# A change to a kernel

A Trainium2 kernel in raw Bass. Each change is traced through the code before it is run; then its result is given, and at the end why.

## The inputs

From the reference program:

~~~python
D_MODEL = 1024
BATCH = 1
SEQ = 512
DEPTH = 2
GRID_W = 64
CTX_LEN = 256
POOL_W = 256
POOL_WINDOWS = (2, 4, 8, 16)
POOL_GROUP = POOL_W // len(POOL_WINDOWS)
CONV_W = 256
CONV_K = 31
DIFF_W = 256
DIFF_HEADS = 4
DIFF_DH = DIFF_W // (2 * DIFF_HEADS)
NA_W = 256
NA_HEADS = 4
NA_DH = NA_W // NA_HEADS
NA_ROWS = 8
NA_COLS = 16
D_MIX = POOL_W + CONV_W + DIFF_W + NA_W
D_FF = 2816
N_MOD = 9
ROPE_BASE = 10000.0
EPS = 1e-6
LN_EPS = 1e-5
Q_BLOCK = 128
NEG_INF = -1e30
OFF_POOL = 0
OFF_CONV = OFF_POOL + POOL_W
OFF_DIFF = OFF_CONV + 2 * CONV_W
OFF_NA = OFF_DIFF + 3 * DIFF_W
D_IN = OFF_NA + 3 * NA_W
kernel_name = "hybrid_parallel_mixer_dit_block"
_drawn_inputs = setup_inputs
def setup_inputs(seed: int = 0) -> dict:
    key = jax.random.key(seed)
    ks = jax.random.split(key, 23)
    nrm = lambda k, shape, s: jax.random.normal(k, shape, jnp.float32) * s
    L, D = DEPTH, D_MODEL
    return {
        'x': nrm(ks[0], (BATCH, SEQ, D), 1.0),
        'c': nrm(ks[1], (BATCH, D), 1.0),
        'ctx': nrm(ks[2], (BATCH, CTX_LEN, D), 1.0),
        'c_ctx': nrm(ks[3], (D,), 1.0),
        'w_mod': nrm(ks[4], (L, D, N_MOD * D), 0.5 * D ** -0.5),
        'b_mod': nrm(ks[5], (L, N_MOD * D), 0.02),
        'g_norm': 1.0 + nrm(ks[6], (L, 3, D), 0.1),
        'ffn_in': nrm(ks[7], (L, 2, D, 2 * D_FF), D ** -0.5),
        'ffn_out': nrm(ks[8], (L, 2, D_FF, D), D_FF ** -0.5),
        'w_in': nrm(ks[9], (L, D, D_IN), D ** -0.5),
        'w_out': nrm(ks[10], (L, D_MIX, D), D_MIX ** -0.5),
        'pool_w': nrm(ks[11], (L, len(POOL_WINDOWS), POOL_GROUP, POOL_GROUP), POOL_GROUP ** -0.5),
        'pool_scale': 1.0 + nrm(ks[12], (L, POOL_W), 0.1),
        'conv_dw': nrm(ks[13], (L, CONV_K, CONV_W), CONV_K ** -0.5),
        'conv_dw_b': nrm(ks[14], (L, CONV_W), 0.02),
        'conv_ln_g': 1.0 + nrm(ks[15], (L, CONV_W), 0.1),
        'conv_ln_b': nrm(ks[16], (L, CONV_W), 0.02),
        'conv_pw': nrm(ks[17], (L, CONV_W, CONV_W), CONV_W ** -0.5),
        'conv_pw_b': nrm(ks[18], (L, CONV_W), 0.02),
        'diff_lambda': nrm(ks[19], (L, 4, DIFF_DH), 0.1),
        'diff_subln_g': 1.0 + nrm(ks[20], (L, 2 * DIFF_DH), 0.1),
        'na_rpb': nrm(ks[21], (L, NA_HEADS, 2 * NA_ROWS - 1, 2 * NA_COLS - 1), 0.1),
        'g_final': 1.0 + nrm(ks[22], (D,), 0.1),
    }
def setup_inputs(seed=0):
    import zlib
    import numpy as np
    out = dict(_drawn_inputs(seed))
    spreads = {}
    factors = {'pool_scale': 2.944,
     'conv_dw_b': 8.0,
     'conv_ln_g': 3.703,
     'conv_ln_b': 23.158,
     'conv_pw_b': 8.0,
     'diff_lambda': 5.851,
     'diff_subln_g': 3.66,
     'na_rpb': 45.157}
    for name, (base, spread) in spreads.items():
        noise = np.random.default_rng([zlib.crc32(name.encode()), seed]).standard_normal(out[name].shape)
        drawn = base * np.exp(spread * noise) if base else spread * noise
        out[name] = jnp.asarray(drawn.astype(out[name].dtype))
    for name, factor in factors.items():
        out[name] = (out[name] * factor).astype(out[name].dtype)
    return out
~~~

## The kernel

This version passes the check below. Parts that the changes do not touch are left out, as marked.

~~~python
import math
import numpy as np
import concourse.bass as bass
from concourse import mybir
F32 = mybir.dt.float32
F32R = mybir.dt.float32r
ALU = mybir.AluOpType
ACT = mybir.ActivationFunctionType
AX_X = mybir.AxisListType.X
P = 128
D = 1024
LAYERS = 2
LAT = 512
CTX = 256
TOK = LAT + CTX
DC = D // P
# ... lines 17 to 19 left out
N_MOD = 9
# ... lines 21 to 30 left out
DH = 64
DIFF_DH = 32
# ... lines 33 to 59 left out
        self.name, self.layer, self.half, self.group = name, layer, half, group
        self.pairs, self.kc, self.tokens, self.first = pairs, kc, tokens, first
        self.next_kc = 0
        self.after_norm = name == "mix_in" or name == "up" and group == 0
def plan_phases():
    out, unit = [], 0
    def add(name, layer, half, group, pairs, kc, tokens):
# ... lines 67 to 72 left out
    for layer in range(LAYERS):
        last = layer == LAYERS - 1
        for half in range(2):
# ... lines 76 to 83 left out
PHASES = plan_phases()
# ... lines 85 to 154 left out
class Tally:
    def __init__(self, engine, sems):
        self.engine, self.sems, self.n = engine, sems, {}
    def wait(self, name, more=1):
        self.n[name] = self.n.get(name, 0) + more
        self.engine.wait_ge(self.sems[name], self.n[name])
    def skip(self, name, more=1):
        self.n[name] = self.n.get(name, 0) + more
# ... lines 163 to 165 left out
def trunk(nc, xT, cond, w_mod, b_mod, gains, g_final, w_up, w_down, w_in, w_out, pool_w, conv_pw,
          conv_vec, conv_taps, lam_in, subln, rpb, consts, rope, pool_inv, masks, out):
    sems = {name: nc.alloc_semaphore(name) for name in SEMAPHORES}
    cursor = [((nc.sbuf_base + 31) // 32) * 32]
    def place(name, shape, dtype=F32, at=None):
        size = 4 * int(np.prod(shape[1:]))
        at = (at + 31) // 32 * 32 if at is not None else None
        if at is None:
            at = cursor[0]
            cursor[0] = at + (size + 31) // 32 * 32
        return nc.alloc_sbuf_tensor_at(name, shape, dtype, offset=at)
# ... lines 177 to 189 left out
    mod_vec = place("mod_vec", [P, 2, LAYERS * N_MOD * DC])
# ... lines 191 to 195 left out
    scale1 = place("scale1", [P, 2, DC])
    gates = place("gates", [P, 2, DC])
    eps_t = place("eps_t", [P, 2])
# ... lines 199 to 209 left out
    nmax = place("nmax", [P, 4])
    esum = place("esum", [P, 4])
# ... lines 212 to 217 stand in the diff
    sq = [place(f"sq{s}", [P, TOK]) for s in range(2)]
# ... lines 219 to 224 stand in the diff
    pool_sb = place("pool_sb", [P, WC, P], at=at_ssq + 4 * WC * W)
    at_y = cursor[0]
    y_hi = place("y_hi", [P, DC, TOK], F32R)
    y_lo = place("y_lo", [P, DC, TOK], F32R)
# ... lines 229 to 235 left out
    first_rows = [place(f"first_rows{i}", [P, 2 * MOD_COLS], at=at_y + c * 4 * TOK) for i, c in enumerate((DC - 1, 2 * DC - 1))]
# ... lines 237 to 261 left out
    ps = nc.alloc_psum_tensor("ps", [P, 8 * 512], F32)
# ... lines 263 to 265 left out
    roots = [turn[:, 0:LAT // 4], turn[:, LAT // 4:LAT // 2]]
    spread = [turn[:, LAT:2 * LAT], turn[:, LAT // 2:LAT]]
# ... lines 268 to 275 left out
    def halves(tokens):
        return ((0, LAT, 0), (LAT, TOK, 1)) if tokens == TOK else ((0, LAT // 2, 0), (LAT // 2, LAT, 0))
# ... lines 278 to 295 left out
    def mod_chunk(layer, i):
        return (layer * N_MOD + i) * DC
# ... lines 298 to 313 left out
    with nc.Block() as block:
        @block.sync
        def _(sp):
# ... lines 317 to 328 left out
            def stack_heads(layer):
                scored = scores_before(layer)
                per_head = diff_scores(layer) // HEADS
                for h in range(HEADS):
# ... lines 333 to 343 left out
                    for s in range(2):
                        c = h // 2
                        rows = slice(DIFF_DH * ((2 * h + s) % 4), DIFF_DH * ((2 * h + s) % 4) + DIFF_DH)
# ... lines 347 to 388 left out
        def _(pool):
# ... lines 390 to 412 left out
            def mixer(layer, mods_before):
                pool.wait_ge(sems["mod_step"], MOD_STEPS * (mods_before - MOD_FIRST))
                pool.dma_start(rope_t[:, :, :], rope).then_inc(sems["rope_tables"], 16)
                pool.wait_ge(sems["norm_sum"], 2 * (2 + 3 * layer))
# ... lines 417 to 422 left out
                pool.wait_ge(sems["y_lo"], y_count(layer, 1))
# ... lines 424 to 426 left out
                def step(instruction):
# ... lines 428 to 431 left out
                for c, inv in enumerate((act_buf, hid_buf)):
# ... lines 433 to 440 left out
                    if c == 0:
                        step(pool.tensor_tensor(pool_a[DH:P, 1:n - 1], pool_b[DH:P, 0:n - 2], pool_b[DH:P, 2:n], ALU.add))
                        halves = (pool_b, pool_a)
                    else:
# ... lines 445 to 447 left out
                        halves = (pool_b, pool_a)
                    for g, buf in enumerate(halves):
                        rows = slice(DH * g, DH * g + DH)
# ... lines 451 to 461 left out
                def mask_band(h, row):
# ... lines 463 to 465 left out
                    pool.tensor_tensor(bands[h][:, :, :], bands[h][:, :, :], m,
                                       (ALU.mult, ALU.add)[row]).then_inc(sems[("band_step", "band_ready")[row]], 1)
# ... lines 468 to 473 left out
                def qk_low(n_split, c):
                    pool.wait_ge(sems["qk_hi"], 4 * layer + n_split + 1)
                    w = TOK if c >= WC or layer < LAYERS - 1 else LAT
                    pool.tensor_tensor(qk_lo[:, c, 0:w], z[:, DIFF_Q + c, 0:w], qk_hi[c][:, 0:w].bitcast(F32),
                                       ALU.subtract).then_inc(sems["qk_lo"], 1)
                pool.wait_ge(sems["rope_done"], layer + 1)
                load_band(HEADS - 1)
                for k, (kind, h, tiles, ctx, last) in enumerate(attention_steps(layer < LAYERS - 1)):
# ... lines 482 to 490 left out
                    e = (k % 2) * 2 + 1
                    t.wait("sums_inverted")
# ... lines 493 to 508 stand in the diff
            for n_phase, (p, (b0, n)) in enumerate(zip(PHASES, MOD_PLAN)):
                if p.name == "mix_in":
# ... lines 511 to 515 left out
                    with loop(pool, b0, b0 + n) as b:
                        fetch_mod(b)
                if p.name == "mix_out" or p.name == "down" and p.group == 1:
# ... lines 519 to 526 stand in the diff
            def split_hi(p, i, s, ahead):
                kc = ahead
                if not kc:
# ... lines 530 to 532 left out
                act.activation(w_hi[s][:, 0:kc, :], raw[s][:, 0:kc, :], ACT.Copy).then_inc(sems["split_hi"], 1)
            def square(src, s, tokens, wait_buffer):
                if wait_buffer is not None:
                    act.wait_ge(sems["sum_squares"], wait_buffer)
                act.activation(sq[s][:, 0:tokens], src, ACT.Square).then_inc(sems["square"], 1)
            def root(tokens, half):
# ... lines 539 to 567 stand in the diff
            def first_copy(j):
                t.wait("first_sum")
                if j >= 2:
                    act.wait_ge(sems["first_turn"], j - 1)
# ... lines 572 to 593 stand in the diff
            t.wait("const_rows", 3)
            t.wait("cond_silu")
            act.wait_ge(sems["first_pad"], 14)
            act.activation(cact_pad[:, :, 0:2], cact[:, :, :].rearrange("p t k -> p k t"), ACT.Copy).then_inc(sems["first_pad"], 1)
# ... lines 598 to 600 left out
            ssq_made[0] += DC - 1
            for s in range(2):
# ... lines 603 to 611 stand in the diff
                n = p.tokens
                h0 = hidden[0]
                pair0 = p.first // 2
                def body(i, ahead):
                    act.wait_ge(sems["unit_done"], 2 * i + (p.first + 1))
                    act.activation(like_unit(act_buf[:, 0:n], n, is_flat(p, i)), of_unit(0, n, is_flat(p, i)), ACT.Silu).then_inc(sems["slot_free0"], 1)
                    split_hi(p, i, 0, ahead)
                    split_hi(p, i, 1, ahead)
                    act.wait_ge(sems["slot_free1"], i + (pair0 + 1))
                    act.activation(h_hi[:, i, 0:n], hid_buf[:, 0:n], ACT.Copy).then_inc(sems["hidden_hi"], 1)
                act.wait_ge(sems["y_lo"], y_made[0])
                for a, b, _ in segments(p, mods):
                    if b - a == 1:
                        body(a, p.kc if b < p.pairs else p.next_kc)
# ... lines 626 to 629 left out
            def down(p, mods, squares):
                n = p.tokens
                pair0 = p.first // 2
                s0 = ssq_made[0]
                def body(i, ahead):
                    for s in range(2):
                        split_hi(p, i, s, ahead)
                        if squares:
                            act.wait_ge(sems[slot_free[s]], i + (pair0 + 1))
                            start = isinstance(i, int) and i == 0
                            square(x[:, 2 * i + s, 0:n], s, n, None if start else 2 * i + (s0 + s - 1))
                for a, b, _ in segments(p, mods):
# ... lines 642 to 645 left out
                    else:
                        with loop(act, a, b) as i:
                            body(i, p.kc)
            def down_last(p, norm):
                i, s0 = p.pairs - 1, ssq_made[0]
                (a0, b0, _), (a1, b1, _) = halves(p.tokens)
                for s in range(2):
                    t.wait("updated")
                    act.wait_ge(sems["sum_squares"], s0 + 2 * i + s - 1)
                    act.activation(sq[s][:, a0:b0], x[:, 2 * i + s, a0:b0], ACT.Square).then_inc(sems["square"], 1)
                root(p.tokens, 0)
                def second_square(s):
                    act.wait_ge(sems[slot_free[s]], p.first // 2 + i + 1)
                    act.activation(sq[s][:, a1:b1], x[:, 2 * i + s, a1:b1], ACT.Square).then_inc(sems["square"], 1)
                split_hi(p, i, 0, p.next_kc)
# ... lines 661 to 667 stand in the diff
                    if m < 2:
                        second_square(m)
# ... lines 670 to 679 stand in the diff
                def body(i, tokens, func, ahead):
                    for s in range(2):
# ... lines 682 to 685 left out
                for a, b, tokens in z_segments(p.layer):
                    func = ACT.Sigmoid if a == CONV_G // 2 else ACT.Copy
                    if b - a == 1:
                        body(a, tokens, func, p.kc if b < p.pairs else p.next_kc)
                    else:
                        with loop(act, a, b) as i:
                            body(i, tokens, func, p.kc)
            def mixer(layer):
# ... lines 694 to 697 left out
                def copy_values(k):
                    act.wait_ge(sems["v_turned"], layer * (TOK // P) + k + 1)
                    act.activation(v_sb[:, k, :], turn[:, 0:512], ACT.Copy).then_inc(sems["v_ready0"], 1)
                def qk_hi_part(c):
                    w = TOK if c >= WC else n
                    act.activation(qk_hi[c][:, 0:w], z[:, DIFF_Q + c, 0:w], ACT.Copy).then_inc(sems["qk_hi"], 1)
                def conv_squares():
                    act.wait_ge(sems["pool_d"], WC * (layer + 1))
                    for c in range(WC):
                        t.wait("conv_cent")
                        act.activation((act_buf, hid_buf)[c][:, 0:n], sq[c][:, 0:n], ACT.Square).then_inc(sems["conv_sq"], 1)
                def conv_root_and_pool():
                    t.wait("conv_var")
                    act.activation(rquad[:, 0:n // 4], outs[:, 0:n // 4], ACT.Sqrt, bias=eps_t[:, 1:2], scale=1.0 / W).then_inc(sems["conv_sqrt"], 1)
                    for c in range(WC):
                        t.wait("pool_mm")
                        act.activation(z[:, POOL_U + c, 0:n], (turn, outs)[c][:, 0:n], ACT.Identity,
                                       scale=cvecs[:, layer, 4, c:c + 1]).then_inc(sems["pool_out"], 1)
                def conv_silu():
                    for c in range(WC):
                        t.wait("conv_norm")
                        act.activation(sq[c][:, 0:n], sq[c][:, 0:n], ACT.Silu, bias=cvecs[:, layer, 2, c:c + 1],
                                       scale=cvecs[:, layer, 1, c:c + 1]).then_inc(sems["conv_act"], 1)
                def conv_bias(c):
                    t.wait("conv_pw")
                    act.activation(z[:, 2 * c, 0:n], outs[:, 0:n], ACT.Identity,
                                   bias=cvecs[:, layer, 3, c:c + 1]).then_inc(sems["conv_out"], 1)
# ... lines 725 to 739 left out
                def exponentials(k, s):
                    kind, h, tiles, ctx, _ = steps[k]
# ... lines 742 to 816 left out
                    act.activation(y_hi[:, m, 0:n], mixed[m][:, 0:n], ACT.Copy).then_inc(sems["y_hi"], 1)
# ... lines 818 to 832 left out
        def _(dve):
            t = Tally(dve, sems)
            y_made, ssq_made, squares_made, hidden = [0], [0], [0], [0]
            def split_lo(p, i, s, ahead):
                kc = ahead
# ... lines 838 to 858 left out
            def mod_quarters(b):
                dve.wait_ge(sems["mod_turned"], b - (MOD_FIRST - 1))
                dve.tensor_reduce(mod_quads[:, :], mod_turn[:, :, :].rearrange("p t (n q) -> p (t n) q", q=QUAD), AX_X,
                                  ALU.add).then_inc(sems["mod_quads"], 1)
            def mod_finish(b):
                dve.wait_ge(sems["mod_sum"], b - (MOD_FIRST - 1))
                dve.tensor_tensor(mod_diag[:, :, :], mod_ps.rearrange("p (n a) -> p n a", a=P // QUAD),
                                  quad_of[:, :].rearrange("p (n a) -> p n a", n=1).to_broadcast([P, 4, P // QUAD]),
                                  ALU.mult).then_inc(sems["mod_diagonal"], 1)
                dve.wait_ge(sems["mod_diagonal"], 2 * b - (2 * MOD_FIRST - 1))
                dve.tensor_reduce(mod_out[:, :], mod_diag[:, :, :], AX_X, ALU.add).then_inc(sems["mod_diagonal"], 1)
                dve.wait_ge(sems["mod_diagonal"], 2 * b - (2 * MOD_FIRST - 2))
                dve.tensor_tensor(mod_vec[:, :, bass.ds(2 * b, 2)], mod_out[:, :].rearrange("p (t c) -> p t c", t=2),
                                  mod_bias[:, :, bass.ds(2 * b, 2)].to_broadcast([P, 2, 2]),
                                  ALU.add).then_inc(sems["mod_vec"], 1)
            def add_squares(m_first, s, tokens, made):
                if m_first:
                    dve.tensor_copy(ssq[:, 0:tokens], sq[s][:, 0:tokens]).then_inc(sems["sum_squares"], 1)
                else:
                    dve.wait_ge(sems["sum_squares"], made)
                    dve.tensor_tensor(ssq[:, 0:tokens], ssq[:, 0:tokens], sq[s][:, 0:tokens], ALU.add).then_inc(sems["sum_squares"], 1)
            def invert_root(tokens, half):
# ... lines 881 to 887 stand in the diff
                mods_ready(layer, 3 * norm + 1)
                a = mod_chunk(layer, 3 * norm + 1)
                for tok in range(2):
# ... lines 891 to 919 stand in the diff
                pair0 = p.first // 2
                h0 = hidden[0]
                def body(i, ahead, with_mod):
# ... lines 923 to 928 left out
                    dve.wait_ge(sems["slot_free0"], i + (pair0 + 1))
                    if h0 or not isinstance(i, int) or i:
                        dve.wait_ge(sems["hidden_lo"], i + h0)
                    else:
                        dve.wait_ge(sems["y_lo"], y_made[0])
                    flat = is_flat(p, i)
                    dve.tensor_tensor(like_unit(hid_buf[:, 0:n], n, flat), like_unit(act_buf[:, 0:n], n, flat), of_unit(1, n, flat),
                                      ALU.mult).then_inc(sems["slot_free1"], 1)
                    split_lo(p, i, 1, ahead)
                    dve.wait_ge(sems["hidden_hi"], i + (h0 + 1))
                    dve.tensor_tensor(h_lo[:, i, 0:n], hid_buf[:, 0:n], h_hi[:, i, 0:n].bitcast(F32), ALU.subtract).then_inc(sems["hidden_lo"], 1)
# ... lines 940 to 971 left out
                            dve.wait_ge(sems["square"], 2 * i + (q0 + s + 1))
# ... lines 973 to 983 left out
            def final_half(half):
                a, b, _ = halves(LAT)[half]
# ... lines 986 to 989 left out
            def down_last(p, b0, mods, norm):
# ... lines 991 to 1002 left out
                def add_square(half):
                    lo, hi, _ = parts[half]
                    dve.wait_ge(sems["square"], q0 + 2 * i + 1 + 2 * half)
                    dve.wait_ge(sems["sum_squares"], s0 + 2 * i + half)
                    dve.tensor_tensor(ssq[:, lo:hi], ssq[:, lo:hi], sq[0][:, lo:hi], ALU.add).then_inc(sems["sum_squares"], 1)
# ... lines 1008 to 1021 left out
                if norm is None:
# ... lines 1023 to 1027 left out
                def after(m):
                    if m == 0:
                        second_update(0)
                        split_lo(p, i, 0, p.next_kc)
                    if m == 1:
                        second_update(1)
                    if m == 2:
# ... lines 1035 to 1043 stand in the diff
                taps = [0]
                with_ctx = layer < LAYERS - 1
                conv_out = CONV_OUT if with_ctx else LAT
                def convolve(n):
                    for _ in range(n):
# ... lines 1049 to 1053 left out
                        if k == 0:
                            ins = dve.tensor_scalar(conv_acc[c][:, 0:conv_out], src, w, cvecs[:, layer, 0, c:c + 1], ALU.mult, ALU.add)
# ... lines 1056 to 1060 left out
                def rope(chunk, table):
                    half = DIFF_DH // 4
                    part = z[:, chunk, 0:LAT]
                    dve.stream_shuffle(sq[0][:, 0:LAT], part, [d ^ half for d in range(DIFF_DH)]).then_inc(sems["rope_step"], 1)
                    dve.tensor_tensor(sq[1][:, 0:LAT], part, rope_t[:, table, :], ALU.mult).then_inc(sems["rope_step"], 1)
                    t.wait("rope_step", 2)
                    dve.tensor_tensor(sq[0][:, 0:LAT], sq[0][:, 0:LAT], rope_t[:, table + 1, :], ALU.mult).then_inc(sems["rope_step"], 1)
                    t.wait("rope_step")
                    dve.tensor_tensor(part, sq[1][:, 0:LAT], sq[0][:, 0:LAT], ALU.add).then_inc(sems["rope_step"], 1)
# ... lines 1070 to 1113 left out
            def mixer(layer):
# ... lines 1115 to 1142 left out
                spread = value_jobs(with_ctx)[-2][-1]
                def maxima(k, s):
                    kind, h, tiles, ctx, _ = steps[k]
# ... lines 1146 to 1164 left out
                def scale_probs(k):
                    kind, h, tiles, ctx, _ = steps[k]
# ... lines 1167 to 1208 left out
                for m in MIX_ORDER:
# ... lines 1210 to 1213 left out
                    t.wait("y_hi")
                    dve.tensor_tensor(y_lo[:, m, 0:n], mixed[m][:, 0:n], y_hi[:, m, 0:n].bitcast(F32), ALU.subtract).then_inc(sems["y_lo"], 1)
                y_made[0] += DC
            t.wait("cond_silu")
            def first_split(s):
                dve.wait_ge(sems["split_hi"], s + 1)
                dve.tensor_tensor(w_lo[s][:, 0:DC, :], raw[s][:, 0:DC, :], w_hi[s][:, 0:DC, :].bitcast(F32), ALU.subtract).then_inc(sems["split_lo"], 1)
            def first_mods(j):
                t.wait("first_turn")
                part = slice(2 * j, 2 * j + 2)
                for tok in range(2):
                    dve.tensor_tensor(mod_vec[:, tok, 0:2 * DC].rearrange("p (w m) -> p w m", w=2)[:, :, part], first_out[j][:, :, :, tok],
                                      mod_bias[:, 0, 0:2 * DC].rearrange("p (w m) -> p w m", w=2)[:, :, part],
                                      ALU.add).then_inc(sems["mod_vec"], 1)
                dve.wait_ge(sems["mod_vec"], 2 * j + 2)
                for tok in range(2):
                    ins = dve.scalar_tensor_tensor(scale1[:, tok, part], mod_vec[:, tok, DC + 2 * j:DC + 2 * j + 2], 1.0,
                                                   gain[:, 0, part], ALU.add, ALU.mult)
                ins.then_inc(sems["first_scale"], 1)
            def first_y():
                (a0, b0, _), (a1, b1, _) = halves(TOK)
                for m in range(DC + 1):
# ... lines 1236 to 1259 stand in the diff
                dve.wait_ge(sems["square"], m + 1)
                add_squares(m == 0, m % 2, TOK, m)
# ... lines 1262 to 1269 left out
            dve.tensor_reduce(quad_of[:, :], blocks, AX_X, ALU.add).then_inc(sems["quadsum"], 1)
            dve.tensor_reduce(mod_turn[:, 0, 0:QUAD], ident[:, :].rearrange("p (a q) -> p q a", q=QUAD), AX_X,
                              ALU.add).then_inc(sems["quadsum"], 1)
# ... lines 1273 to 1290 left out
        def _(pe):
            t = Tally(pe, sems)
            y_made, hidden, ssq_made, squares_made = [0], [0], [0], [0]
# ... lines 1294 to 1304 left out
            def norm_reduce(tokens, half):
                a, b, _ = halves(tokens)[half]
                q = (b - a) // 4
                for src, last in ((ssq, False), (sq[1], True)):
                    pe.wait_ge(sems["square" if last else "sum_squares"], (squares_made if last else ssq_made)[0])
                    for g in range(4):
                        mm = pe.matmul(roots[half][32 * g:32 * g + 32, 0:q], ones[:, 0:32], src[:, a + q * g:a + q * g + q],
                                       start=not last, stop=last)
                mm.then_inc(sems["norm_sum"], 1)
            def norm_spread(tokens, half):
                a, b, _ = halves(tokens)[half]
                q = (b - a) // 4
# ... lines 1317 to 1323 stand in the diff
                    pe.wait_ge(sems[f"mod_first{b}"], 16)
                if j:
                    pe.wait_ge(sems["first_rows"], j)
                else:
                    pe.wait_ge(sems["first_pad"], 15)
                for k in range(DC):
                    g = k % 4
# ... lines 1331 to 1336 stand in the diff
                        at = MOD_COLS * w + P * c
                        mm = pe.matmul(first_out[j][:, w, c, :], first_rows[j % 2][:, at:at + P], kind_of[:, :], start=True, stop=True)
                mm.then_inc(sems["first_turn"], 1)
            def run_last(p, b0, with_mod, rhs_hi, rhs_lo):
                i = p.pairs - 1
                (a0, c0, _), (a1, c1, _) = halves(p.tokens)
                for s in range(2):
                    pe.wait_ge(sems["split_lo"], 2 * i + p.first + s + 1)
                    pe.wait_ge(sems[slot_free[s]], p.first // 2 + i)
                    for k in range(p.kc):
                        mm = product(s, k, p.kc, rhs_hi, rhs_lo, [(a0, c0, 0)])
# ... lines 1348 to 1350 left out
                for s in range(2):
                    for k in range(p.kc):
                        if s == 0 and k == p.kc // 3:
# ... lines 1354 to 1360 stand in the diff
                ssq_made[0] += 1
                squares_made[0] += 2
            def run(p, b0, mods, rhs_hi, rhs_lo, ready, made):
                pair0 = p.first // 2
                def body(i, first, with_mod, tokens):
                    def unit_ready(s):
                        pe.wait_ge(sems["split_lo"], 2 * i + (p.first + s + 1))
                        if pair0 or not first:
                            pe.wait_ge(sems[slot_free[s]], i + pair0)
                    if first and p is PHASES[0]:
                        for k in range(p.kc):
                            pe.wait_ge(sems[ready], made + 2 * k + 2)
                            for s in range(2):
                                if k == 0:
                                    unit_ready(s)
# ... lines 1376 to 1383 stand in the diff
                        for half, (a, b, _) in enumerate(parts):
# ... lines 1385 to 1391 stand in the diff
                                        if k == 0 and half == 0:
                                            unit_ready(s)
                                        if s == 0:
                                            pe.wait_ge(sems[ready], made + half * DC + k + 1)
                                        mm = product(s, k, p.kc, rhs_hi, rhs_lo, [(a, b, a)])
                                        if k == p.kc - 1 and half == len(parts) - 1:
                                            mm.then_inc(sems["unit_done"], 1)
                        pe.wait_ge(sems[ready], made + 2 * DC)
                    elif first and p.name == "mix_out":
                        t.wait("head_sq")
                        for s, lo, hi in ((0, 0, 2), (None, 0, 0), (0, 2, 4), (1, 0, 4), (0, 4, 7), (1, 4, 7), (0, 7, 8), (1, 7, 8)):
                            if s is None:
                                for a, b in spans(tokens):
                                    mm = pe.matmul(turn[:, a:b], pairsum[:, :], act_buf[:, a:b], start=True, stop=True)
# ... lines 1406 to 1438 left out
            def mixer(layer):
# ... lines 1440 to 1474 left out
                def conv_spread():
# ... lines 1476 to 1478 left out
                    for g in range(4):
                        row, rows = (pick[:, g - 1, :], P) if g else (ones[0:1, :], 1)
# ... lines 1481 to 1495 left out
                def scores(k, s):
                    kind, h, tiles, ctx, _ = steps[k]
# ... lines 1498 to 1505 left out
                    else:
                        rows = slice(DH * (h % 2), DH * (h % 2) + DH)
# ... lines 1508 to 1542 left out
                def head_values(h, part, i, n_iter):
                    rows = slice(DH * (h % 2), DH * (h % 2) + DH)
# ... lines 1545 to 1558 left out
                def transpose_probs(k, s):
                    kind, h, tiles, ctx, _ = steps[k]
# ... lines 1561 to 1606 left out
                t.skip("head_out")
                t.skip("exp", 2)
                pe.wait_ge(sems["exp"], t.n["exp"])
            t.wait("cond_silu")
            t.wait("const_rows", 3)
            ssq_made[0] += DC - 1
# ... lines 1613 to 1622 stand in the diff
                    if p.name != "up" or p.group == 0:
                        made = y_made[0] - (DC if p.name == "mix_out" else 2 * DC)
                    run(p, b0 - p.after_norm, mods, y_hi, y_lo, "y_lo", made)
                    if p.name == "mix_in":
                        mixer(p.layer)
                        y_made[0] += DC
                    if p.name == "mix_out":
                        y_made[0] += 2 * DC
# ... lines 1631 to 1641 left out
def _weight_units(w, groups=1):
    rows, cols = w.shape
    return w.reshape(groups, rows // groups // P, P, cols // P, P).transpose(0, 3, 2, 1, 4)
def _constants():
# ... lines 1646 to 1656 left out
    scale = np.float32(DIFF_DH ** -0.5)
# ... lines 1658 to 1670 left out
def _layout(x, c, ctx, c_ctx, w_mod, b_mod, g_norm, ffn_in, ffn_out, w_in, w_out, pool_w, pool_scale,
            conv_dw, conv_dw_b, conv_ln_g, conv_ln_b, conv_pw, conv_pw_b, diff_lambda, diff_subln_g,
            na_rpb, g_final):
    tokens = np.concatenate([x[0], ctx[0]], 0)
# ... lines 1675 to 1678 left out
    bias = _feature_major(b_mod.reshape(-1))
# ... lines 1680 to 1711 left out
~~~

## The check

Each version is built for the chip and then run in the instruction-level simulator with its race detector on. The run must end, and the outputs must be finite and agree with the reference within bounds. A version can fail by a data race, a semaphore race, a deadlock, NaN or inf, wrong values, a read of memory that it has not written, or a refusal by the build. The simulator fills memory that was never written with NaN and refuses most reads of bytes that still belong to an earlier tile.

## Change 1, to the kernel above

~~~diff
--- before.py
+++ after.py
@@ -212,6 +212,7 @@
     rsum = place("rsum", [P, 4])
     nrsum = place("nrsum", [P, 4])
     pick = place("pick", [P, 3, P])
+    warm = place("warm", [P, 1])
     act_buf = place("act_buf", [P, TOK])
     hid_buf = place("hid_buf", [P, TOK])
     at_sq = cursor[0]
@@ -219,6 +220,7 @@
     at_rstd = cursor[0]
     rstd = place("rstd", [P, POOL_LEN])
     rquad = rstd[:, 0:TOK // 4]
+    rquads = [rstd[:, 0:LAT // 4], rstd[:, LAT // 4:LAT // 2]]
     at_ssq = cursor[0]
     ssq = place("ssq", [P, TOK])
     pw_sb = place("pw_sb", [P, WC, W], at=at_ssq)
@@ -493,16 +495,6 @@
                     factor = nrsum[:, e - 1:e] if kind == "diff" else rsum[:, e:e + 1]
                     factor = factor.to_broadcast([P, keys.stop - keys.start])
                     pool.tensor_tensor(e_sb[:, e, keys], e_sb[:, e, keys], factor, ALU.mult).then_inc(sems["half_scaled"], 1)
-            def normalize(tokens):
-                a, b, _ = halves(tokens)[1]
-                norms[0] += 1
-                pool.wait_ge(sems["rstd_copied"], norms[0])
-                for m in range(DC):
-                    if m >= 2:
-                        pool.wait_ge(sems["affine"], 2 * DC * (norms[0] - 1) + DC + m - 1 if norms[0] > 1 else 2 * m - 2)
-                    pool.tensor_tensor(sq[m % 2][:, a:b], x[:, m, a:b], rstd[:, a:b], ALU.mult).then_inc(sems["normed1"], 1)
-            norms = [0]
-            normalize(TOK)
             pool.wait_ge(sems[f"mod_first{MOD_FIRST - 1}"], 16)
             fetch_mod(MOD_FIRST, wait=False)
             fetched = MOD_FIRST + 1
@@ -519,8 +511,6 @@
                     if n_phase + 1 < len(PHASES) and MOD_PLAN[n_phase + 1][1]:
                         fetch_mod(MOD_PLAN[n_phase + 1][0])
                         fetched = MOD_PLAN[n_phase + 1][0] + 1
-                    if n_phase + 1 < len(PHASES):
-                        normalize(p.tokens)
         @block.scalar
         def _(act):
             t = Tally(act, sems)
@@ -539,29 +529,27 @@
                 a, b, _ = halves(tokens)[half]
                 q = (b - a) // 4
                 t.wait("norm_sum")
-                act.activation(rquad[:, 0:q], roots[half][:, 0:q], ACT.Sqrt, bias=eps_t[:, 0:1], scale=1.0 / D).then_inc(sems["norm_sqrt"], 1)
-            def copy_spread(tokens):
-                a, b, _ = halves(tokens)[1]
-                t.wait("spread1")
-                act.activation(rstd[:, a:b], spread[1][:, 0:b - a], ACT.Copy).then_inc(sems["rstd_copied"], 1)
+                act.activation(rquads[half][:, 0:q], roots[half][:, 0:q], ACT.Sqrt, bias=eps_t[:, 0:1], scale=1.0 / D).then_inc(sems["norm_sqrt"], 1)
             def make_y(layer, norm, tokens, after=None):
                 t.wait("scale_ready")
                 shift = mod_chunk(layer, 3 * norm)
-                for half, (a, b, k) in enumerate(halves(tokens)):
-                    for m in range(DC):
-                        buf = (act_buf, hid_buf)[m % 2]
-                        t.wait(f"normed{half}")
-                        if m >= 2:
-                            act.wait_ge(sems["y_lo"], y_made[0] + half * DC + m - 1)
-                        act.activation(buf[:, a:b], sq[m % 2][:, a:b], ACT.Identity,
-                                       bias=mod_vec[:, k, shift + m:shift + m + 1],
-                                       scale=scale1[:, k, m:m + 1]).then_inc(sems["affine"], 1)
-                        t.wait("affine")
-                        if half == 0:
-                            act.activation(y_hi[:, m, a:b], buf[:, a:b], ACT.Copy).then_inc(sems["y_hi"], 1)
-                            if after:
-                                after(m)
+                a, b, k = halves(tokens)[0]
+                for m in range(DC):
+                    t.wait("normed0")
+                    act.activation(y_hi[:, m, a:b], sq[m % 2][:, a:b], ACT.Identity,
+                                   bias=mod_vec[:, k, shift + m:shift + m + 1]).then_inc(sems["y_hi"], 1)
+                    if after:
+                        after(m)
+                a, b, k = halves(tokens)[1]
+                for m in range(DC):
+                    t.wait("normed1")
+                    act.activation(y_hi[:, m, a:b], sq[m % 2][:, a:b], ACT.Identity,
+                                   bias=mod_vec[:, k, shift + m:shift + m + 1]).then_inc(sems["y_hi"], 1)
+                if norm != 1:
+                    load_silu()
                 y_made[0] += 2 * DC
+            def load_silu():
+                act.activation(warm[:, :], eps_t[:, 0:1], ACT.Silu)
             y_made = [0]
             ssq_made = [0]
             hidden = [0]
@@ -572,22 +560,18 @@
                 act.activation(first_rows[j % 2][:, :], first_ps, ACT.Copy).then_inc(sems["first_rows"], 1)
             def first_y():
                 (a0, b0, _), (a1, b1, _) = halves(TOK)
+                first_copy(0)
                 for m in range(DC):
                     buf = (act_buf, hid_buf)[m % 2]
                     if m % 2 == 0:
-                        first_copy(m // 2)
                         t.wait("first_scale")
                     t.wait("normed0")
-                    if m >= 2:
-                        act.wait_ge(sems["y_lo"], 2 * m - 2)
-                    act.activation(buf[:, a0:b0], sq[m % 2][:, a0:b0], ACT.Identity, bias=mod_vec[:, 0, m:m + 1],
-                                   scale=scale1[:, 0, m:m + 1]).then_inc(sems["affine"], 1)
-                    t.wait("affine")
-                    act.activation(y_hi[:, m, a0:b0], buf[:, a0:b0], ACT.Copy).then_inc(sems["y_hi"], 1)
+                    act.activation(y_hi[:, m, a0:b0], sq[m % 2][:, a0:b0], ACT.Identity, bias=mod_vec[:, 0, m:m + 1]).then_inc(sems["y_hi"], 1)
+                    if m % 2 == 0 and m < DC - 2:
+                        first_copy(m // 2 + 1)
                     t.wait("normed1")
-                    act.activation(buf[:, a1:b1], sq[m % 2][:, a1:b1], ACT.Identity, bias=mod_vec[:, 1, m:m + 1],
-                                   scale=scale1[:, 1, m:m + 1]).then_inc(sems["affine"], 1)
-                    t.skip("affine")
+                    act.activation(y_hi[:, m, a1:b1], sq[m % 2][:, a1:b1], ACT.Identity, bias=mod_vec[:, 1, m:m + 1]).then_inc(sems["first_hi"], 1)
+                load_silu()
                 y_made[0] += 2 * DC
             t.wait("cond", 16)
             act.activation(cact[:, :, :], cvec[:, :, :], ACT.Silu).then_inc(sems["cond_silu"], 1)
@@ -603,9 +587,7 @@
                 act.wait_ge(sems[raw_loaded[s]], 16)
                 act.activation(w_hi[s][:, 0:DC, :], raw[s][:, 0:DC, :], ACT.Copy).then_inc(sems["split_hi"], 1)
             root(TOK, 0)
-            t.wait("spread0")
             root(TOK, 1)
-            copy_spread(TOK)
             first_y()
             t.wait("inputs", 16 * 9)
             def up(p, mods):
@@ -661,7 +643,6 @@
                 if norm is None:
                     second_square(0)
                     second_square(1)
-                    t.wait("spread0")
                     root(p.tokens, 1)
                     return
                 def after(m):
@@ -670,10 +651,7 @@
                     if m == 2:
                         split_hi(p, i, 1, p.next_kc)
                     if m == 3:
-                        t.wait("spread0")
                         root(p.tokens, 1)
-                    if m == 6:
-                        copy_spread(p.tokens)
                 make_y(*norm, p.tokens, after)
                 ssq_made[0] += DC
             def mix_in(p):
@@ -881,7 +859,7 @@
                 a, b, _ = halves(tokens)[half]
                 q = (b - a) // 4
                 t.wait("norm_sqrt")
-                dve.reciprocal(rquad[:, 0:q], rquad[:, 0:q]).then_inc(sems["rstd"], 1)
+                dve.reciprocal(rquads[half][:, 0:q], rquads[half][:, 0:q]).then_inc(sems["rstd"], 1)
             def mods_ready(layer, i):
                 dve.wait_ge(sems["mod_vec"], (mod_chunk(layer, i) + DC) // 2)
             def make_scale(layer, norm):
@@ -891,29 +869,30 @@
                     ins = dve.scalar_tensor_tensor(scale1[:, tok, :], mod_vec[:, tok, a:a + DC], 1.0,
                                                    gain[:, 3 * layer + norm, :], ALU.add, ALU.mult)
                 ins.then_inc(sems["scale_ready"], 1)
-            def make_y(tokens, after=None):
-                (a0, b0, _), (a1, b1, _) = halves(tokens)
+            def make_y(layer, norm, tokens, after=None):
+                (a0, b0, k0), (a1, b1, k1) = halves(tokens)
+                shift = mod_chunk(layer, 3 * norm)
+                t.wait("scale_ready")
                 t.wait("spread0")
                 for m in range(DC + 1):
                     if m < DC:
-                        if m >= 2:
-                            t.wait("affine")
-                        dve.tensor_tensor(sq[m % 2][:, a0:b0], x[:, m, a0:b0], spread[0][:, 0:b0 - a0], ALU.mult).then_inc(sems["normed0"], 1)
+                        dve.scalar_tensor_tensor(sq[m % 2][:, a0:b0], x[:, m, a0:b0], scale1[:, k0, m:m + 1], spread[0][:, 0:b0 - a0],
+                                                 ALU.mult, ALU.mult).then_inc(sems["normed0"], 1)
                     if m:
                         t.wait("y_hi")
-                        buf = (act_buf, hid_buf)[(m - 1) % 2]
-                        dve.tensor_tensor(y_lo[:, m - 1, a0:b0], buf[:, a0:b0], y_hi[:, m - 1, a0:b0].bitcast(F32),
-                                          ALU.subtract).then_inc(sems["y_lo"], 1)
+                        dve.scalar_tensor_tensor(y_lo[:, m - 1, a0:b0], sq[(m - 1) % 2][:, a0:b0], mod_vec[:, k0, shift + m - 1:shift + m],
+                                                 y_hi[:, m - 1, a0:b0].bitcast(F32), ALU.add, ALU.subtract).then_inc(sems["y_lo"], 1)
                     if after:
                         after(m)
-                t.skip("affine", 2)
-                for m in range(DC):
-                    t.wait("affine")
-                    buf = (act_buf, hid_buf)[m % 2]
-                    dve.tensor_copy(y_hi[:, m, a1:b1], buf[:, a1:b1]).then_inc(sems["y_hi"], 1)
-                    t.wait("y_hi")
-                    dve.tensor_tensor(y_lo[:, m, a1:b1], buf[:, a1:b1], y_hi[:, m, a1:b1].bitcast(F32),
-                                      ALU.subtract).then_inc(sems["y_lo"], 1)
+                t.wait("spread1")
+                for m in range(DC + 1):
+                    if m < DC:
+                        dve.scalar_tensor_tensor(sq[m % 2][:, a1:b1], x[:, m, a1:b1], scale1[:, k1, m:m + 1], spread[1][:, 0:b1 - a1],
+                                                 ALU.mult, ALU.mult).then_inc(sems["normed1"], 1)
+                    if m:
+                        t.wait("y_hi")
+                        dve.scalar_tensor_tensor(y_lo[:, m - 1, a1:b1], sq[(m - 1) % 2][:, a1:b1], mod_vec[:, k1, shift + m - 1:shift + m],
+                                                 y_hi[:, m - 1, a1:b1].bitcast(F32), ALU.add, ALU.subtract).then_inc(sems["y_lo"], 1)
                 y_made[0] += 2 * DC
             def up(p, b0, mods):
                 n = p.tokens
@@ -1035,9 +1014,9 @@
                         add_square(1)
                     if m == 3:
                         split_lo(p, i, 1, p.next_kc)
-                    if m == 5:
+                    if m == 4:
                         invert_root(p.tokens, 1)
-                make_y(p.tokens, after)
+                make_y(*norm, p.tokens, after)
             def mix_in(p):
                 layer = p.layer
                 t.n["zeros"] = layer
@@ -1236,24 +1215,24 @@
                     if m < DC:
                         if m % 2 == 0:
                             first_mods(m // 2)
-                        if m >= 2:
-                            dve.wait_ge(sems["affine"], 2 * m - 3)
                         if m == 0:
                             t.wait("spread0")
-                        dve.tensor_tensor(sq[m % 2][:, a0:b0], x[:, m, a0:b0], spread[0][:, 0:b0 - a0], ALU.mult).then_inc(sems["normed0"], 1)
+                            t.wait("spread1")
+                        if m % 2 == 0:
+                            dve.wait_ge(sems["first_scale"], m // 2 + 1)
+                        dve.scalar_tensor_tensor(sq[m % 2][:, a0:b0], x[:, m, a0:b0], scale1[:, 0, m:m + 1], spread[0][:, 0:b0 - a0],
+                                                 ALU.mult, ALU.mult).then_inc(sems["normed0"], 1)
+                        dve.scalar_tensor_tensor(sq[m % 2][:, a1:b1], x[:, m, a1:b1], scale1[:, 1, m:m + 1], spread[1][:, 0:b1 - a1],
+                                                 ALU.mult, ALU.mult).then_inc(sems["normed1"], 1)
                     if m == 0:
                         first_split(1)
                     if m:
                         t.wait("y_hi")
-                        buf = (act_buf, hid_buf)[(m - 1) % 2]
-                        dve.tensor_tensor(y_lo[:, m - 1, a0:b0], buf[:, a0:b0], y_hi[:, m - 1, a0:b0].bitcast(F32),
-                                          ALU.subtract).then_inc(sems["y_lo"], 1)
-                        dve.wait_ge(sems["affine"], 2 * m)
-                        dve.tensor_copy(y_hi[:, m - 1, a1:b1], buf[:, a1:b1]).then_inc(sems["first_hi"], 1)
+                        dve.scalar_tensor_tensor(y_lo[:, m - 1, a0:b0], sq[(m - 1) % 2][:, a0:b0], mod_vec[:, 0, m - 1:m],
+                                                 y_hi[:, m - 1, a0:b0].bitcast(F32), ALU.add, ALU.subtract).then_inc(sems["y_lo"], 1)
                         t.wait("first_hi")
-                        dve.tensor_tensor(y_lo[:, m - 1, a1:b1], buf[:, a1:b1], y_hi[:, m - 1, a1:b1].bitcast(F32),
-                                          ALU.subtract).then_inc(sems["y_lo"], 1)
-                t.skip("affine", 2 * DC)
+                        dve.scalar_tensor_tensor(y_lo[:, m - 1, a1:b1], sq[(m - 1) % 2][:, a1:b1], mod_vec[:, 1, m - 1:m],
+                                                 y_hi[:, m - 1, a1:b1].bitcast(F32), ALU.add, ALU.subtract).then_inc(sems["y_lo"], 1)
                 y_made[0] += 2 * DC
             t.wait("first_in", 32)
             for m in range(DC - 1):
@@ -1317,7 +1296,7 @@
                 t.wait("rstd")
                 for g in range(4):
                     row, rows = (pick[:, g - 1, :], P) if g else (ones[0:1, :], 1)
-                    mm = pe.matmul(spread[half][:, q * g:q * g + q], row, rquad[0:rows, 0:q], start=True, stop=True)
+                    mm = pe.matmul(spread[half][:, q * g:q * g + q], row, rquads[half][0:rows, 0:q], start=True, stop=True)
                 mm.then_inc(sems[f"spread{half}"], 1)
             def first_mods(j):
                 for b in (j, MOD_FIRST // 2 + j):
@@ -1331,6 +1310,7 @@
                     mm = pe.matmul(first_ps[QUAD * g:QUAD * g + QUAD, :], cact_pad[:, k, :], mod_start[:, j::MOD_FIRST // 2, k, :],
                                    start=(k < 4), stop=(k >= 4))
                 mm.then_inc(sems["first_sum"], 1)
+            def first_turn(j):
                 pe.wait_ge(sems["first_rows"], j + 1)
                 for w in range(2):
                     for c in range(MOD_COLS // P):
@@ -1354,7 +1334,7 @@
                             ssq_made[0] += DC - 1
                             squares_made[0] += DC
                             norm_reduce(p.tokens, 0)
-                        if s == 1 and k == 0:
+                        if s == 0 and k == p.kc // 3 + 5:
                             norm_spread(p.tokens, 0)
                         mm = product(s, k, p.kc, rhs_hi, rhs_lo, [(a1, c1, LAT)])
                     mm.then_inc(sems["unit_done"], 1)
@@ -1376,8 +1356,10 @@
                                 mm = product(s, k, p.kc, rhs_hi, rhs_lo, even_spans(tokens))
                                 if k == p.kc - 1:
                                     mm.then_inc(sems["unit_done"], 1)
-                            if k % 2 == 0 and k < DC - 2:
-                                first_mods(1 + k // 2)
+                            if k in (1, 3):
+                                first_mods(2 + k // 2)
+                            if k in (2, 4):
+                                first_turn(1 + k // 2)
                         t.wait("inputs", 16 * 9)
                     elif first and p.after_norm:
                         parts = [h for h in halves(p.tokens) if h[1] <= tokens]
@@ -1385,7 +1367,7 @@
                             for step in range(LAG[half] + p.kc):
                                 if half == 0 and step == 3 and pair0:
                                     norm_reduce(p.tokens, 1)
-                                if half == 0 and step == 6 and pair0:
+                                if half == 0 and step == 5 and pair0:
                                     norm_spread(p.tokens, 1)
                                 for s, k in ((0, step), (1, step - LAG[half])):
                                     if 0 <= k < p.kc:
@@ -1613,10 +1595,13 @@
             squares_made[0] += DC
             pe.wait_ge(sems["pick"], 4)
             norm_reduce(TOK, 0)
+            norm_reduce(TOK, 1)
+            first_mods(0)
             norm_spread(TOK, 0)
-            norm_reduce(TOK, 1)
             norm_spread(TOK, 1)
-            first_mods(0)
+            first_turn(0)
+            first_mods(1)
+            first_turn(1)
             y_made[0] += 2 * DC
             for p, (b0, mods) in zip(PHASES, MOD_PLAN):
                 if p.name in ("up", "mix_in", "mix_out"):
~~~

### Trace

1. Hunks in diff order.
- Buffers: adds `warm` [P,1] and `rquads`, two views of `rstd`: columns 0:128 and 128:256.
- Pool: `normalize` goes, with its `rstd_copied` and `affine` waits.
- ACT: `root` writes `rquads[half]`; `copy_spread` and the `spread0` waits go. `make_y` and `first_y` write `y_hi` directly from `sq`. `load_silu` and earlier `first_copy` calls are added.
- DVE: `make_y` and `first_y` use `scalar_tensor_tensor` for both halves. `invert_root` for half 1 moves from m=5 to m=4.
- PE: `first_mods` is split, with a new `first_turn`. `norm_spread` moves to k=kc//3+5, and to step 5. The prelude becomes reduce 0, reduce 1, mods 0, spread 0, spread 1, turn 0, mods 1, turn 1.

2. New operands. The scaling instruction reads `x` and `scale1` from SBUF and `spread[...]` from PSUM: a single PSUM tensor. The low-part instruction reads `sq`, `mod_vec` and `y_hi`, all SBUF from partition 0. Both are ordinary VectorE forms. Algebra: sq = x·scale·rstd, y_hi = rounded(sq+shift), y_lo = (sq+shift)−y_hi. Values agree with the old form.

3. Is `sq` overwritten too early in `make_y`? At m=2 DVE writes `sq[0]`. Iteration 1 waited for `y_hi` of m=0, so ACT has read it, and DVE's own `y_lo` read came before in its FIFO. At m=7 the same holds for m=5. The m=8 trip only drains. The second half uses disjoint columns, and PE's `norm_reduce(...,1)` read of `sq[1]` finishes before `t.wait("spread1")` passes. Safe.

4. Do the scalars exist? `dve.wait_ge(sems["first_scale"], m // 2 + 1)` covers `scale1`. `first_mods` waits `mod_vec` at 2j+2, covering the shift columns. Later norms wait `scale_ready`, and `mods_ready(layer, 3*norm+1)` covers the earlier shift chunk too. `warm` is never read, and `eps_t` was already an operand of `root`.

5. Can `first_y` deadlock?
- Prelude: turn 0 needs `first_rows` 1, given by `first_copy(0)` ahead of the loop. Turn 1 needs copy 1, which ACT makes at m=0 after `normed0`; DVE needs only turn 0 for that.
- k=1: mods 2 needs `y_lo` 4, from DVE trip 2. DVE trip 2 awaits `y_hi` and `first_hi` of ACT trip 1, which come before `first_copy(2)`, so DVE trip 2 does not depend on it.
- k=2: turn 2 needs `y_lo` 6 (trip 3) and `first_rows` 3. DVE trip 4 then reads turn 2's output.
- k=3: mods 3 needs `y_lo` 8, from trip 4, and feeds copy 3 at ACT m=4. k=4: turn 3 needs `y_lo` 10, trip 5; DVE trip 6 consumes it.
The chain advances. `y_hi` and `first_hi` each get 8 increments, as waited.

6. `first_rows[0]` lies at chunk 7 of `y_hi`, `first_rows[1]` at chunk 7 of `y_lo`. ACT writes `y_hi[:,7]` after `normed0` 8, and DVE waited for the fourth `first_turn` in trip 6. All PE reads are finished. Copy 2 reuses buffer 0 after `first_turn` ≥ 1. The aliasing closes.

7. `rquads` in later norms: PE reduces half 0 in `run_last`, and `norm_spread` follows at kc//3+5, index 7 when kc=8, inside the loop. Half 1 is reduced at step 3 of the next phase and spread at step 5. DVE inverts after trip 4, by which time five `normed0` and four new `y_lo` increments exist; PE reaches step 3 with three. ACT's `after(3)` precedes that. No cycle there. The final norm's DVE lines are omitted.

8. PSUM banks. `roots = [turn[:, 0:LAT // 4], turn[:, LAT // 4:LAT // 2]]` is `turn` columns 0:128 and 128:256. `spread[1]` is 256:512 and `spread[0]` 512:1024. A 512-column fp32 matmul region filling one bank fits `turn` starting on a bank, so both roots and `spread[1]` share one bank, across all four quadrants. The declaration of `turn` is omitted; with q=128, `spread[0]` spans 512 columns.

9. Who separates accesses to that bank in the prelude? Previously: reduce 0; `norm_spread(TOK, 0)` with `t.wait("rstd")`; reduce 1. That wait followed DVE's reciprocal, hence ACT's Sqrt read of `roots[0]`. Now reduce 1 follows reduce 0 directly. Its only waits are `sum_squares` at `ssq_made` and `square` at `squares_made`, the same values reduce 0 already met. ACT's `root(TOK, 0)` starts on `norm_sum` 1, set by the last matmul of reduce 0, and reads `turn[:, 0:128]`. PE meanwhile writes `turn[32g:32g+32, 128:192]` (q=64) in eight matmuls. Nothing orders these two.

10. Would disjoint columns excuse it? The Trainium skill's PSUM page states that a TensorE write and a ScalarE read in one bank × quadrant at once raise `PSUM_COLLISION`, including at disjoint columns, and that the hardware does not arbitrate. All four quadrants are hit by both. The separate `rquads` remove only the SBUF hazard.

11. Do later norms share this? There, reduce 1 comes after `norm_spread(...,0)` and its `rstd` wait, so ordered. Prelude `norm_spread(TOK,1)` waits for `rstd` 2, after both Sqrt reads. `first_ps` takes 2·256 columns, a full bank; its placement is omitted. `first_turn(1)` waits for a copy issued after DVE read `first_out[0]`, so even one shared `first_out` bank is ordered.

12. Weighing: legality, counts, aliases and values close. The remaining fault is the prelude's unordered PE write of `roots[1]` beside ACT's read of `roots[0]` in one bank, met before any output. The forecast is a PSUM bank conflict. The doubt is how strictly the detector treats disjoint columns of a bank.

Verdict before the run: it fails with a data race (chance of passing: 35 in 100).

### Result

The version failed with a data race.

~~~text
PsumBankConflict: PSUM bank conflict (core 0): Activation READ(ps) and the earlier PE WRITE(ps) both use PSUM bank 4, partitions 0-31, and nothing orders them: the earlier instruction is PE instruction #13 and engine Activation is only synchronized with PE instructions through #8.
Prior Instruction I-8249 :  PE Matmult wait:S[square]>=8 out=[dt.float32@ps_set+2176:[[4096, 32], [1, 64]]] in=[dt.float32@sq1_92_set+512:[[768, 128], [1, 64]], dt.float32@ones_r_73_set:[[128, 128], [1, 32]]] start_tensor_calc=False stop_tensor_calc=True tile_size=(128, 32) tile_position=(0, 0) 
Current Instruction I-1420 : ACT Activation wait:S[norm_sum]>=1 out=[dt.float32@rstd_93_set:[[792, 128], [1, 128]]] in=[dt.float32@ps_set+2048:[[4096, 128], [1, 128]], dt.float32@eps_t_72_set:[[2, 128], [1, 1]], 0.0009765625, 0] func=ActivationFunctionType.Sqrt  update:S[norm_sqrt]++1
~~~

## Trying a fix

Step 9 found this fault: PE Matmult I-8249 writes `ps` columns 2176 onward, which are `roots[1]`, while ACT's Sqrt I-1420 reads 2048 onward, `roots[0]`, both in bank 4. The message's `norm_sum` wait reaches only PE #8. The second reduce must wait for `norm_sqrt` 1.

~~~diff
--- before.py
+++ after.py
@@ -1596,4 +1596,5 @@
             pe.wait_ge(sems["pick"], 4)
             norm_reduce(TOK, 0)
+            pe.wait_ge(sems["norm_sqrt"], 1)
             norm_reduce(TOK, 1)
             first_mods(0)
~~~

ACT raises `norm_sqrt` once its read of `roots[0]` is complete, and that read needs only `norm_sum` 1, so the new wait closes no cycle. The second increment follows reduce 1, hence the wait, so the count is ordered. `norm_spread(TOK, 1)` still waits for the second reciprocal before it writes bank 4. The doubt is a second fault behind the first, such as Pool's earlier `fetch_mod`, whose body is left out. Chance of passing: 77 in 100.

The patched version failed with a data race.

~~~text
RaceCondition: Single-core race (core 0)
WRITE(sq1_92) without proper synchronization with prior op READ(sq1_92) which is DVE instruction #28, but this WRITE is only synchronized with DVE instructions through #25.
Prior Instruction I-3702 : DVE TensorScalarPtr wait:S[y_hi]>=2 out=[dt.float32r@y_lo_98_set+768:[[6144, 128], [1, 512]]] in=[dt.float32@sq1_92_set:[[768, 128], [1, 512]], dt.float32@mod_vec_64_set+1:[[288, 128], [1, 1]], dt.float32@y_hi_97_set+768:[[6144, 128], [1, 512]]] op0=AluOpType.add reverse0=False op1=AluOpType.subtract reverse1=False apply_transpose=False is_tensor_scalar_addr=False is_scalar_tensor_tensor=True is_tensor_tensor_scan=False negate_second_output=False  update:S[y_lo]++1
[cut]
~~~

### A second try, on top of the first

The first fault is gone; a hidden one shows. The current instruction is cut, but counting DVE's lines fits `first_y`. I-3702, #28, is the low part of chunk 1 in trip 2, reading `sq[1]`; #26 and #27 scale chunk 2, and #25 is the `scale1` instruction covered by the `first_scale` wait. Trip 3 skips that wait and overwrites `sq[1]`. The change made DVE both reader and rewriter of `sq`, and step 3's trust in its FIFO was wrong. A rewrite must await the earlier low parts: `y_lo` 2m-2, two per trip, from m=2. Even trips already pass through `first_scale`. Both loops of `make_y` repeat the slip, with one `y_lo` per trip: `y_made[0]` + m-1, plus DC in the second half. These are the counts that the old ACT lines awaited.

~~~diff
--- before.py
+++ after.py
@@ -877,4 +877,6 @@
                 for m in range(DC + 1):
                     if m < DC:
+                        if m >= 2:
+                            dve.wait_ge(sems["y_lo"], y_made[0] + m - 1)
                         dve.scalar_tensor_tensor(sq[m % 2][:, a0:b0], x[:, m, a0:b0], scale1[:, k0, m:m + 1], spread[0][:, 0:b0 - a0],
                                                  ALU.mult, ALU.mult).then_inc(sems["normed0"], 1)
@@ -888,4 +890,6 @@
                 for m in range(DC + 1):
                     if m < DC:
+                        if m >= 2:
+                            dve.wait_ge(sems["y_lo"], y_made[0] + DC + m - 1)
                         dve.scalar_tensor_tensor(sq[m % 2][:, a1:b1], x[:, m, a1:b1], scale1[:, k1, m:m + 1], spread[1][:, 0:b1 - a1],
                                                  ALU.mult, ALU.mult).then_inc(sems["normed1"], 1)
@@ -1219,4 +1223,6 @@
                             t.wait("spread0")
                             t.wait("spread1")
+                        if m >= 2:
+                            dve.wait_ge(sems["y_lo"], 2 * m - 2)
                         if m % 2 == 0:
                             dve.wait_ge(sems["first_scale"], m // 2 + 1)
~~~

Each new wait counts only `y_lo` increments that DVE issued earlier in its own order, so none can deadlock, and each covers the last read of the `sq` columns about to be rewritten. `y_made[0]` is raised only after both loops, so it is the right base. The first writes of each half are ordered through the spread waits. What remains is a further fault in left-out lines, such as Pool's earlier fetch or a later phase. Chance of passing: 77 in 100.

The patched version passed the check.

The run confirms both repairs together under the check; the patched version was not run on a chip. The added order removes both faults that the messages report. For the `sq` fault the run shows only that the check is satisfied; whether a chip would go wrong there without the `y_lo` waits is not shown. PE's second reduce gives up its overlap with ACT's first Sqrt; putting `norm_spread(TOK, 0)` back between the reduces would also order them. In `first_y` the even trips needed no new wait, since `first_scale` covers them. The two `make_y` waits were not tested alone. `make_y` raises `y_made[0]` once, after both of its loops, so the wait in its second half adds `DC`.

## Why change 1 failed

The rule comes from the PSUM page of the Trainium skill: two engines may not use one bank × quadrant unordered, disjoint columns included. Before the change, `norm_spread(TOK, 0)` stood between the two reduces, and its `t.wait("rstd")` followed DVE's reciprocal and so ACT's Sqrt. The page reports that a TensorE write overlapping a ScalarE read raises `PSUM_COLLISION` and mostly gives the reader wrong data. By that page a chip would show the fault when the two accesses overlap in time; that is not run here.

The second fault has its own rule. The check does not take DVE's issue order as proof that an earlier read has ended: a later DVE write to the same columns needs a wait or an explicit drain that covers that read. Before the change, the low parts read `act_buf` and `hid_buf`, which ACT rewrote only after a `y_lo` wait. DVE's rewrite of `sq` followed ACT's read of it through `affine`.

The trace in hindsight. Steps 9 and 10 decided the first failure. They name the exact pair, the 64-column write beside the 128-column Sqrt read, and the rule that disjoint columns do not excuse it. Step 8 inferred the bank position because the declaration of `turn` is omitted; element 2048 in the message confirms it. The result also settles step 12's doubt: disjoint columns did not excuse the pair.

Step 3 was wrong to close the reuse of `sq`: the `y_hi` wait covers ACT's read, but FIFO order did not cover DVE's own read for the check. Step 3 also looked only at `make_y`, while the second message fits `first_y`, where no step checked the reuse of `sq`. Step 12's claim that only the PSUM fault remained falls with it. The first failure hid this one until PE waited for the Sqrt. Step 11 left the placement of `first_ps` unseen.

To carry over. When a change brings two PE calls together, list the waits of the call that used to stand between them, and check whether they kept another engine's read of the same PSUM bank × quadrant apart from the next write, even at other columns. When a change makes one engine's compute instructions both the last reader and the next writer of a buffer, look for a wait or an explicit drain that covers the read; its queue order alone does not satisfy the check.
